# A change to a kernel

A Trainium2 kernel in raw Bass for eight cores. Each change is traced through the code before it is run; then its result is given, and at the end why.

## The inputs

From the reference program:

~~~python
D_MODEL = 1024
BATCH = 16
SEQ = 256
DEPTH = 2
DEC_BATCH = 4
DEC_SEQ = 2048
GRID_W = 64
N_DIR = 2
S5_WIDTH = D_MODEL // 2
S5_GROUP_CH = 16
S5_GROUPS = S5_WIDTH // S5_GROUP_CH
S5_STATE = 64
GLA_WIDTH = D_MODEL // 2
GLA_HEADS = 4
GLA_DV = GLA_WIDTH // GLA_HEADS
GLA_DK = GLA_DV // 2
GLA_KEY_WIDTH = GLA_HEADS * GLA_DK
GLA_GATE_RANK = 16
GLA_GATE_NORM = 16.0
GLA_CHUNK = 32
EPS = 1e-6
IN_WIDTHS = (S5_WIDTH, S5_WIDTH, GLA_KEY_WIDTH, GLA_KEY_WIDTH, GLA_WIDTH, GLA_WIDTH, GLA_GATE_RANK, D_MODEL, D_MODEL)
D_IN = sum(IN_WIDTHS)
def setup_inputs(seed: int = 0) -> dict:
    key = jax.random.key(seed)
    ks = jax.random.split(key, 32)
    nrm = lambda i, shape, s=1.0: s * jax.random.normal(ks[i], shape, jnp.float32)
    d = D_MODEL
    lam_im_base = math.pi * jnp.arange(S5_STATE, dtype=jnp.float32)
    return {
        'x_prompt': nrm(0, (BATCH, SEQ, d)),
        'x_sample': nrm(1, (DEC_BATCH, DEC_SEQ, d)),
        'c': nrm(2, (DEC_BATCH, d)),
        'state_s5_re': nrm(3, (DEC_BATCH, DEPTH, N_DIR, S5_GROUPS, S5_STATE), 0.3),
        'state_s5_im': nrm(4, (DEC_BATCH, DEPTH, N_DIR, S5_GROUPS, S5_STATE), 0.3),
        'state_gla': nrm(5, (DEC_BATCH, DEPTH, N_DIR, GLA_HEADS, GLA_DK, GLA_DV), 0.3),
        'c_ctx': nrm(6, (d,)),
        'norm_g': 1.0 + nrm(7, (DEPTH, d), 0.02),
        'w_mod': nrm(8, (DEPTH, d, 3 * d), d ** -0.5),
        'b_mod': nrm(9, (DEPTH, 3 * d), 0.02),
        'w_in': nrm(10, (DEPTH, d, D_IN), d ** -0.5),
        'gla_wg_up': nrm(11, (DEPTH, N_DIR, GLA_GATE_RANK, GLA_KEY_WIDTH), GLA_GATE_RANK ** -0.5),
        'gla_bg': nrm(12, (DEPTH, N_DIR, GLA_KEY_WIDTH), 0.1),
        'gla_norm_g': 1.0 + nrm(13, (DEPTH, GLA_WIDTH), 0.02),
        's5_lam_re': -0.5 + nrm(14, (DEPTH, N_DIR, S5_GROUPS, S5_STATE), 0.01),
        's5_lam_im': lam_im_base + nrm(15, (DEPTH, N_DIR, S5_GROUPS, S5_STATE), 0.01),
        's5_log_dt': jax.random.uniform(ks[16], (DEPTH, N_DIR, S5_GROUPS), jnp.float32,
                                        math.log(1e-3), math.log(1e-1)),
        's5_b_re': nrm(17, (DEPTH, S5_GROUPS, S5_STATE, S5_GROUP_CH), (2 * S5_GROUP_CH) ** -0.5),
        's5_b_im': nrm(18, (DEPTH, S5_GROUPS, S5_STATE, S5_GROUP_CH), (2 * S5_GROUP_CH) ** -0.5),
        's5_c_re': nrm(19, (DEPTH, S5_GROUPS, S5_GROUP_CH, S5_STATE), S5_STATE ** -0.5),
        's5_c_im': nrm(20, (DEPTH, S5_GROUPS, S5_GROUP_CH, S5_STATE), S5_STATE ** -0.5),
        's5_d': nrm(21, (DEPTH, S5_WIDTH)),
        'w_glu': nrm(22, (DEPTH, S5_WIDTH, S5_WIDTH), S5_WIDTH ** -0.5),
        'b_glu': nrm(23, (DEPTH, S5_WIDTH), 0.02),
        'w_pa': nrm(24, (DEPTH, S5_WIDTH, d), S5_WIDTH ** -0.5),
        'w_pb': nrm(25, (DEPTH, GLA_WIDTH, d), GLA_WIDTH ** -0.5),
        'w_o': nrm(26, (DEPTH, d, d), d ** -0.5),
        'final_norm_g': 1.0 + nrm(27, (d,), 0.02),
    }
~~~

## The kernel

This version passes the check below. Parts that the changes do not touch are left out, as marked.

~~~python
import math
import numpy as np
from contextlib import ExitStack
import concourse.bass as bass
import concourse.mybir as mybir
from concourse.bass_utils import run_bass_kernel_spmd
F32 = mybir.dt.float32
BF16 = mybir.dt.bfloat16
I32 = mybir.dt.int32
AF = mybir.ActivationFunctionType
ALU = mybir.AluOpType
AP = bass.AP
D = 1024
DIN = 4624
DEPTH = 2
NSEG = 8
T = NSEG * 256
NT = T // 128
NTT = T // 512
NR = T // 16
NK = 24
RING = 7
NROW = T // 64
NP = NROW + 64
MAGIC = 12582912.0
TWO_PI = 2.0 * math.pi
class Stream:
    def __init__(self, sem, name, step, known):
        self.sem, self.name, self.step, self.n = sem, name, step, 0
        self.known = known
        self.at = {}
    def inc(self, ins, *key):
        self.n += self.step
        self.at[key] = self.n
        ins.then_inc(self.sem, self.step)
        return ins
    def value(self, key):
        if key in self.at:
            return self.at[key]
        return self.known[self.name][key] if self.known is not None else 1
class Eng:
# ... lines 42 to 44 left out
    def wait_ge(self, st, *key):
        v = st.value(key)
        if self.seen.get(st.name, 0) < v:
            self.i.wait_ge(st.sem, v)
            self.seen[st.name] = v
    def on(self, ins, st, *key):
        v = st.value(key)
        if self.seen.get(st.name, 0) < v:
            ins._wait_ge(st.sem, v)
            self.seen[st.name] = v
        return ins
def build(known=None):
# ... lines 57 to 59 left out
    def stream(name, step=1):
        streams[name] = Stream(es.enter_context(nc.semaphore(name)), name, step, known)
        return streams[name]
    pe, act, dve, pool, sp = Eng(nc.tensor), Eng(nc.scalar), Eng(nc.vector), Eng(nc.gpsimd), Eng(nc.sync)
    def din(name, shape):
        return nc.dram_tensor(name, list(shape), F32, kind="ExternalInput")
    def dout(name, shape):
        return nc.dram_tensor(name, list(shape), F32, kind="ExternalOutput")
# ... lines 68 to 89 left out
    xs_d = nc.dram_tensor("xs_scr", [128, 8 * T], F32, kind="Internal")
    TB_Bt = [nc.dram_tensor("tb_bt%d" % l, [128, 16384], BF16, kind="Internal") for l in range(DEPTH)]
# ... lines 92 to 95 left out
    class Region:
        def __init__(self, start):
            self.top = start
        def __call__(self, name, cols, dt, parts=128):
            off = self.top
            self.top = off + (cols * size[dt] + 31) // 32 * 32
            return nc.alloc_sbuf_tensor_at(name, [parts, cols], dt, offset=off)
    def V(t, rowlen, off, dims, p0=0, np_=128):
        return AP(t, p0 * rowlen + off, [[rowlen, np_]] + [list(d) for d in dims])
# ... lines 105 to 107 left out
    WBF = [keep("wbf%d" % i, 2048, BF16) for i in range(RING)]
# ... lines 109 to 120 left out
    modv = keep("modv", 24, F32)
    gs = keep("gs", 8, F32)
    gate_l = keep("gate_l", 8, F32)
    fng = keep("fng", 8, F32)
# ... lines 125 to 127 left out
    vecs = [keep("vecs%d" % l, 44, F32) for l in range(DEPTH)]
    PH = keep.top
# ... lines 130 to 132 left out
    r = Region(PH)
    XT = [r("xt%d" % i, 8 * 512, F32) for i in range(2)]
    sq0 = r("sq0", 8 * 512, BF16)
    rstd0 = r("rstd0", 512, F32)
    rstmp0 = r("rstmp0", 512, F32)
# ... lines 138 to 142 left out
    pidx = r("pidx", 2 + NP, F32)
    freq = r("freq", 2, F32)
# ... lines 145 to 158 stand in the diff
            b = lambda n, c, dt: r(n + tag, c, dt)
            self.Tz = [b("Tz_m%d" % i, 3072, BF16) for i in range(2)]
# ... lines 161 to 164 left out
            self.Bc = b("Bc", 512, F32)
            self.Cc = b("Cc", 512, F32)
# ... lines 167 to 190 left out
    Bt = r("Bt", 16384, BF16)
# ... lines 192 to 214 left out
    nbg = r("nbg", 4, F32)
# ... lines 216 to 235 left out
    PS = [es.enter_context(nc.psum_tensor("ps%d" % i, [128, 512], F32)) for i in range(8)]
    PSB = [p.bitcast(BF16) for p in PS]
    def hTs(kt, t0, n):
        return hT[:, kt * T + t0: kt * T + t0 + n]
    s_const = stream("const")
# ... lines 241 to 247 stand in the diff
    s_pos = stream("pos")
    s_posa = stream("posa")
    s_xin = [stream("xin_%d" % i, 16) for i in range(2)]
    s_xadd = stream("xadd")
    s_xst = [stream("xst_%d" % i, 16) for i in range(2)]
    s_nsq = stream("nsq")
    s_nmm = stream("nmm")
    s_nrt = stream("nrt")
    s_nre = stream("nre")
    s_nx = stream("nx")
    s_hT = stream("hT_done")
# ... lines 259 to 266 left out
    s_tin = stream("tab_in", 16)
# ... lines 268 to 281 left out
    s_so = stream("s5_out", 16)
# ... lines 283 to 293 left out
    s_nbg = stream("nbg_v")
# ... lines 295 to 317 left out
    s_mm = stream("mg_mm")
    s_ma = stream("mg_a")
# ... lines 320 to 328 stand in the diff
    for b in range(12):
        wblk("mod", 0, b, w_mod_d, 8, b * 256, 256)
    for l in range(DEPTH):
# ... lines 332 to 343 left out
        for part, (wp, mcol) in enumerate(((w_pa_d, 2576), (w_pb_d, 3600))):
            for b in range(4):
                wblk("p%d" % part, l, b, wp, 4, b * 256, 256)
                wblk("m%d" % part, l, b, w_in_d, 8, mcol + b * 256, 256)
                if l + 1 < DEPTH:
                    k = part * 4 + b
                    for i in range(k * 12 // 8, (k + 1) * 12 // 8):
                        wblk("mod", l + 1, i, w_mod_d, 8, i * 256, 256)
        for b in range(4):
            wblk("wo", l, b, w_o_d, 8, b * 256, 256)
# ... lines 354 to 361 stand in the diff
        return w, kt, c0, n
    def w_view(name, l, i):
        w, kt, c0, n = w_shape(name, l, i)
        return WBF[ring[(name, l, i)] % RING][:, 0:kt * n].rearrange("p (k n) -> p k n", k=kt)
    def w_end(name, l, i):
        if name == "mod":
            return s_mod_mm, (l, i)
        if name == "u":
            return s_um, (l, 15)
        if name == "ga":
            return s_gam, (l, i * 2 + 1, NTT - 1)
        if name == "glu":
            return s_lm, (l, 3, NTT - 1)
        if name == "gl":
            return s_glm, (l, NTT - 1)
        if name in ("q", "k"):
            return s_qm, (l, i, name, NTT - 1)
        if name == "v":
# ... lines 380 to 385 stand in the diff
        while issued[0] <= order[(name, l, i)]:
# ... lines 387 to 404 stand in the diff
        if l == 1:
            pool.wait_ge(s_lgm, 0, 1, 1, NTT - 1)
        with nc.allow_non_contiguous_dma(reason="small"):
            s_wgu.inc(pool.i.dma_start(out=wgu.rearrange("r (d n) -> r d n", d=2), in_=wgu_d.ap()[l].rearrange("d r n -> r d n")), l)
    def pe_w(name, l, i):
        pe.wait_ge(s_win[ring[(name, l, i)] % RING], name, l, i)
        return w_view(name, l, i)
# ... lines 412 to 465 left out
        s_par.inc(s.dma_start(out=flags[:], in_=flags_d.ap()), "flags")
        s_par.inc(s.dma_start(out=condT[:], in_=cond_d.ap()), "cond")
        s_par.inc(s.dma_start(out=fng[:], in_=fng_d.ap()), "fng")
# ... lines 469 to 481 left out
    def sp_tab_in_store(l, b, i):
        jq, d, n = b // 2, b % 2, b * 2 + i
        sp.wait_ge(s_ta, l, "stg", b, i)
        dst = AP(TB_Bt[l], (jq * 4 + i * 2) * 1024 + d * 128, [[16384, 128], [256, 8], [1, 128]])
        s_tst[n % 2].inc(sp.i.dma_start(out=dst, in_=V(TAB[l].stg[n % 2], 1024, 0, [[128, 8], [1, 128]])), l, b, i)
    def sp_tab_gt_store(l, b):
        jq, d = b // 2, b % 2
        sp.wait_ge(s_tv, l, "GTc", b)
# ... lines 490 to 494 left out
    def tables_end(eng, l):
        for d in range(2):
            eng.wait_ge(s_tst[d], l, 7, d)
            eng.wait_ge(s_tgo[d], l, 6 + d)
            eng.wait_ge(s_tzo[d], l, 2 + d)
        eng.wait_ge(s_tao, l)
        eng.wait_ge(s_tp, l, "AA")
        eng.wait_ge(s_tm, l, "Z", 7, 1)
    def sp_x(tt):
        if tt >= 2:
            sp.wait_ge(s_hT, 0, tt - 2)
            sp.wait_ge(s_xst[tt % 2], tt - 2)
        src = V(x_d, 8 * T, tt * 512, [[T, 8], [1, 512]])
        s_xin[tt % 2].inc(sp.i.dma_start(out=V(XT[tt % 2], 4096, 0, [[512, 8], [1, 512]]), in_=src), tt)
    def sp_xs(tt):
        sp.wait_ge(s_xadd, tt)
        dst = V(xs_d, 8 * T, tt * 512, [[T, 8], [1, 512]])
        s_xst[tt % 2].inc(sp.i.dma_start(out=dst, in_=V(XT[tt % 2], 4096, 0, [[512, 8], [1, 512]])), tt)
    def sp_tables_in(l):
        s = sp.i
        tables_end(sp, l)
        if l == 0:
            sp.wait_ge(s_hT, 0, NTT - 1)
# ... lines 518 to 528 stand in the diff
    def sp_tables_in2(l):
        sp.wait_ge(s_xm, l, 15)
        for d in range(2):
            s_tin3.inc(sp.i.dma_start(out=GT[d][:], in_=TB_GT[l][d].ap()), l, 1 + d)
    def sp_s5_out(l):
        sp.wait_ge(s_cv, l, "end")
        s_so.inc(sp.i.dma_start(out=s5o_d.ap()[l], in_=E[1][:]), l)
# ... lines 536 to 543 left out
    def sp_gla_out(l, c, k, d):
        si = 2 * d + (k // 2) % 2
# ... lines 546 to 570 stand in the diff
        if b == 0 and l == 1:
            pe.wait_ge(s_lgv, 0, 1, 1, "KE")
            pe.wait_ge(s_ov, 0, 1, 1, NTT - 1)
        for oc in range(2):
            col = b * 2 + oc
            for kt in range(8):
# ... lines 577 to 588 stand in the diff
        pe.wait_ge(s_nsq, l, tt)
        for c in range(8):
            mm = pe.i.matmul(PS[bank][:], onesD[:], sq[:, c * 512:(c + 1) * 512], start=(c == 0), stop=(c == 7))
        s_nmm.inc(mm, l, tt)
    def act_norm_rt(l, tt, rs_tmp, rstd, bank):
        s_nrt.inc(act.on(act.i.activation(rs_tmp[:], PS[bank][:], AF.Ln, bias=eps_t[:, 0:1], scale=1.0), s_nmm, l, tt), l, tt)
        act.wait_ge(s_nrt, l, tt)
# ... lines 596 to 603 stand in the diff
        act.wait_ge(s_mod, l, "gs")
# ... lines 605 to 610 stand in the diff
    def dve_pos():
        dve.wait_ge(s_posa, "freq")
        for c in range(4):
            ins = dve.i.tensor_scalar(pang[:, c * NP:(c + 1) * NP], pidx[:, 2:2 + NP], freq[:, (c % 2):(c % 2) + 1],
                                      (c // 2) * (math.pi / 2), ALU.mult, ALU.add)
        s_pos.inc(ins, "ang")
# ... lines 617 to 620 left out
    def dve_range(st, key, t1, t2, ang):
        st.inc(dve.i.tensor_scalar(t1, ang, 1.0 / TWO_PI, MAGIC, ALU.mult, ALU.add), *key, 1)
        dve.wait_ge(st, *key, 1)
        st.inc(dve.i.tensor_scalar(t1, t1, -MAGIC, None, ALU.add), *key, 2)
        dve.wait_ge(st, *key, 2)
        st.inc(dve.i.scalar_tensor_tensor(t2, t1, -TWO_PI, ang, ALU.mult, ALU.add), *key, 3)
        dve.wait_ge(st, *key, 3)
        st.inc(dve.i.tensor_scalar(t2, t2, -math.pi, math.pi, ALU.max, ALU.min), *key)
    def dve_x(tt):
        xt = XT[tt % 2]
        dve.wait_ge(s_xin[tt % 2], tt)
        dve.wait_ge(s_pos, "pet")
        for h in range(2):
            xv = V(xt, 4096, h * 2048, [[512, 4], [64, 8], [1, 64]])
            if h == 0:
                pv = V(pet, 4 * NP, tt * 8, [[NP, 4], [1, 8], [0, 64]])
            else:
                pv = V(pet, 4 * NP, NROW, [[NP, 4], [0, 8], [1, 64]])
            ins = dve.i.tensor_tensor(xv, xv, pv, ALU.add)
        s_xadd.inc(ins, tt)
    def dve_tables(l):
# ... lines 642 to 650 left out
        for comp, dst in ((0, t.lrd), (1, t.th)):
            op(v.tensor_tensor(V(dst, 32, 0, [[16, 2], [1, 16]]), V(t.lam, 64, comp * 16, [[32, 2], [1, 16]]),
# ... lines 653 to 658 left out
            op(v.tensor_tensor(V(t.mag, W // 2, d * 384, [[NK, 16], [1, NK]]), V(t.lrd, 32, d * 16, [[1, 16], [0, NK]]), kb, ALU.mult), "mag", d)
# ... lines 660 to 672 stand in the diff
        half = [[16, 2], [1, 16]]
        w1, w2 = V(t.Ddg, 512, 0, half), V(t.Ddg, 512, 32, half)
        w3, den = V(t.Ddg, 512, 64, half), V(t.Ddg, 512, 96, half)
        op(v.tensor_scalar(w1, are, -1.0, None, ALU.add), "z1")
        op(v.tensor_tensor(den, lr, lr, ALU.mult), "z2")
        op(v.tensor_tensor(w2, li, li, ALU.mult), "z3")
        op(dve.on(v.tensor_tensor(den, den, w2, ALU.add), s_tv, l, "z3"), "z4")
# ... lines 680 to 682 left out
        op(dve.on(v.tensor_tensor(w2, w2, w3, ALU.add), s_tv, l, "z7"), "z8")
# ... lines 684 to 688 left out
        dve.wait_ge(s_tv, l, "zoh")
# ... lines 690 to 709 stand in the diff
            q = [[m, 4], [16, nk], [1, 16]]
# ... lines 711 to 717 stand in the diff
        def toeplitz(b, g2):
# ... lines 719 to 727 left out
            op(dve.on(v.tensor_tensor(tzv, V(t.Ddg, 512, 0, t128) if d == 0 else tzv, V(t.tz1, 512, 0, t128), ALU.add), s_tv, l, "tz1", b, g2), "tz", b, g2)
            dve.wait_ge(s_tv, l, "tz", b, g2)
        for b in range(9):
            for i in range(2):
                if b < 8:
                    d = b % 2
                    if b >= 2:
                        dve.wait_ge(s_tm, l, "Z", b - 2, 1)
                        if i == 1:
# ... lines 737 to 751 stand in the diff
            act.wait_ge(s_ov, 0, 1, 1, NTT - 1)
            act.wait_ge(s_om, 0, 1, 1, NTT - 1)
        s_ta.inc(act.on(act.i.activation(t.ldt[:], t.ldt[:], AF.Exp), s_par2[l], "all"), l, "dt")
        yield
# ... lines 756 to 758 left out
        yield
        yield
        for b in range(-1, 8):
            for i in range(2):
                if b >= 0:
                    jq, d, n = b // 2, b % 2, b * 2 + i
                    act.wait_ge(s_tm, l, "Bt", b, i)
                    if n >= 2:
                        act.wait_ge(s_tst[n % 2], l, (n - 2) // 2, i)
                    for comp in range(2):
                        ins = act.i.copy(V(t.stg[n % 2], 1024, comp * 64, [[256, 4], [128, 2], [1, 64]]), V(PSB[6], 1024, comp * 128, [[256, 4], [64, 2], [1, 64]]))
# ... lines 770 to 774 left out
    def pe_tables(l):
        t = TAB[l]
        for _ in range(3):
            yield
        for b in range(-1, 8):
            for i in range(2):
                if b >= 0:
                    d = b % 2
                    pe.wait_ge(s_tv, l, "BtT", b)
# ... lines 784 to 792 left out
                    pe.wait_ge(s_tv, l, "GTc", b)
                    pe.wait_ge(s_tv, l, "GTp", b)
# ... lines 795 to 807 left out
    def sp_tables(l):
        for _ in range(3):
            yield
        for b in range(-1, 8):
            for i in range(2):
# ... lines 813 to 818 left out
                yield
        sp_tab_tz_store(l, 3)
        sp.wait_ge(s_tp, l, "AA")
        s_tao.inc(sp.i.dma_start(out=TB_A[l].ap(), in_=TAB[l].AA[:]), l)
# ... lines 823 to 828 stand in the diff
    def pe_u(l):
        if l == 1:
# ... lines 831 to 837 stand in the diff
        wv = [pe_w("u", l, wb) for wb in range(2)]
        pe.wait_ge(s_hT, l, NTT - 1)
        for s in range(16):
            if s >= 8:
                pe.wait_ge(s_uea if s % 2 == 0 else s_uev, l, s - 8)
            for wb in range(2):
                for kt in range(8):
                    mm = pe.i.matmul(PS[s % 8][:, wb * 256:(wb + 1) * 256], V(hT, 8 * T, kt * T + s, [[16, 128]]), wv[wb][:, kt, :], start=(kt == 0), stop=(kt == 7))
# ... lines 846 to 854 left out
    def s5_space(eng, l):
# ... lines 856 to 862 stand in the diff
            tables_end(eng, 0)
            eng.wait_ge(s_tv, 0, "tz", 7, 1)
            eng.wait_ge(s_nx, 0, NTT - 1)
            for tt in range(NTT):
                eng.wait_ge(s_xst[tt % 2], tt)
            eng.wait_ge(s_hT, 0, NTT - 1)
# ... lines 869 to 880 left out
    def pe_x(l):
        pe.wait_ge(s_tin, l)
# ... lines 883 to 911 left out
    def dve_chain(l):
# ... lines 913 to 919 left out
        if l == 1:
            dve.wait_ge(s_so, 0)
# ... lines 922 to 961 left out
    def pe_ga(l):
        for q in range(16):
            oc, tt = q // 4, q % 4
            wv = pe_w("ga", l, oc // 2)
# ... lines 966 to 972 left out
    def act_ga(l, q):
        oc, tt = q // 4, q % 4
        act.wait_ge(s_gam, l, oc, tt)
# ... lines 976 to 1028 left out
    def pe_glu(l):
        wv = pe_w("glu", l, 0)
        pe.wait_ge(s_yte, l, 3, 1)
        for q in range(16):
            oc, tt = q // 4, q % 4
# ... lines 1034 to 1038 left out
    def act_glu(l):
        for q in range(16):
            oc, tt = q // 4, q % 4
            act.wait_ge(s_lm, l, oc, tt)
# ... lines 1043 to 1045 left out
    def dve_glu(l):
        for q in range(16):
            oc, tt = q // 4, q % 4
            o = oc * T + tt * 512
            sg_ = sgtA[q % 2]
            s_lv.inc(dve.on(dve.i.tensor_tensor(sg_[:], yT[:, o:o + 512], sg_[:], ALU.mult), s_la, l, oc, tt), l, "t", q)
            s_lv.inc(dve.on(dve.i.tensor_tensor(ya[:, o:o + 512], ya[:, o:o + 512], sg_[:], ALU.mult), s_lv, l, "t", q), l, oc, tt)
    def pe_gla_in(l):
        wv = pe_w("gl", l, 0)
        for tt in range(NTT):
            pe.wait_ge(s_la, l, 2 + tt // 4, tt % 4)
            for kt in range(8):
                mm = pe.i.matmul(PS[tt][0:16, :], wv[:, kt, :], hTs(kt, tt * 512, 512), start=(kt == 0), stop=(kt == 7))
            s_glm.inc(mm, l, tt)
    def act_gla_in(l):
        act.wait_ge(s_lv, l, 3, NTT - 1)
# ... lines 1062 to 1069 stand in the diff
            pe.wait_ge(s_oa, l, 0, 1, NTT - 1, "rt")
            pe.wait_ge(s_ov, l, 0, 1, NTT - 1)
        for which in ("q", "k"):
            wv = pe_w(which, l, c)
            for tt in range(NTT):
# ... lines 1075 to 1079 left out
                for kt in range(8):
                    mm = pe.i.matmul(PS[g][:], wv[:, kt, :], hTs(kt, tt * 512, 512), start=(kt == 0), stop=(kt == 7))
                s_qm.inc(mm, l, c, which, tt)
                g += 1
        wv = pe_w("v", l, c)
# ... lines 1085 to 1099 left out
        for tt in range(NTT):
            s_qe.inc(act.on(act.i.mul(QF[:, tt * 512:(tt + 1) * 512], PS[tt][:], 0.125), s_qm, l, c, "q", tt), l, c, "q", tt)
        for tt in range(NTT):
# ... lines 1103 to 1108 left out
        for tt in range(NTT):
# ... lines 1110 to 1124 left out
    def act_prep(l, c):
        a = act.i
        act.wait_ge(s_nbg, l)
# ... lines 1128 to 1136 left out
        for tt in range(NTT):
# ... lines 1138 to 1208 left out
                    s_sv.inc(dve.on(v.tensor_tensor(Tn[:], PS[b][:, 0:128], GEXT[d][:], ALU.add), s_gx[d], l, c), l, c, "T", k, d)
                else:
                    keep_ = EBF[d] if k % 2 == 0 else EBL[d]
                    s_sv.inc(dve.on(v.scalar_tensor_tensor(Tn[:], Tc[:], keep_[:, pv:pv + 1], PS[b][:, 0:128], ALU.mult, ALU.add), s_sv, l, c, "T", k - 1, d), l, c, "T", k, d)
# ... lines 1213 to 1256 left out
        for i, (h2, tt) in enumerate(items):
# ... lines 1258 to 1277 left out
        for i, (h2, tt) in enumerate(items):
# ... lines 1279 to 1300 left out
        for i, (h2, tt) in enumerate(items):
# ... lines 1302 to 1307 left out
    def pe_gb(l):
        pe.wait_ge(s_oa, l, 1, 1, NTT - 1, "rt")
        pe.wait_ge(s_ov, l, 1, 1, NTT - 1)
        for q in range(16):
            oc, tt = q // 4, q % 4
            wv = pe_w("gb", l, oc // 2)
# ... lines 1314 to 1319 left out
    def act_gb(l):
        for q in range(16):
            oc, tt = q // 4, q % 4
            act.wait_ge(s_gbm, l, oc, tt)
# ... lines 1324 to 1326 left out
    def dve_gb(l):
        for q in range(16):
            oc, tt = q // 4, q % 4
            o = oc * T + tt * 512
            s_gbv.inc(dve.on(dve.i.tensor_tensor(yb[:, o:o + 512], yb[:, o:o + 512], GBT[q % 2][:], ALU.mult), s_gba, l, oc, tt), l, oc, tt)
    MERGE = [(part, b, oc2, tt) for part in range(2) for b in range(4) for oc2 in range(2) for tt in range(NTT)]
# ... lines 1333 to 1335 left out
    def pe_merge(l):
        tab = pe_tables(1) if l == 0 else iter(())
        pe.wait_ge(s_gbv, l, 3, NTT - 1)
        pe.wait_ge(s_gba, l, 3, NTT - 1)
        for q, (part, b, oc2, tt) in enumerate(MERGE):
            wp, wm = pe_w("p%d" % part, l, b), pe_w("m%d" % part, l, b)
            if q >= 2:
                pe.wait_ge(s_mv, l, *MERGE[q - 2])
            src = ya if part == 0 else yb
            b1, b2 = PS[(q % 2) * 2], PS[(q % 2) * 2 + 1]
            for kt in range(8):
                pe.i.matmul(b1[:], wm[:, kt, oc2 * 128:(oc2 + 1) * 128], hTs(kt, tt * 512, 512), start=(kt == 0), stop=(kt == 7))
            for kt in range(4):
                mm = pe.i.matmul(b2[:], wp[:, kt, oc2 * 128:(oc2 + 1) * 128], src[:, kt * T + tt * 512: kt * T + (tt + 1) * 512], start=(kt == 0), stop=(kt == 3))
            s_mm.inc(mm, l, part, b, oc2, tt)
            if l == 0:
                if q % 3 == 0:
                    step(tab)
                if (oc2, tt) == (1, NTT - 1):
                    for i in mod_of(part, b):
                        pe_mod(1, i)
        drain(tab)
    def act_merge(l):
# ... lines 1359 to 1445 stand in the diff
        pool_wgu(0)
        pool_tables(0)
        for l in range(DEPTH):
# ... lines 1449 to 1452 left out
            pool_w("wo", l, 3)
    def prog_sp():
        sp_params()
# ... lines 1456 to 1465 stand in the diff
            tab = sp_tables(1) if l == 0 else iter(())
            sp_tables_in2(l)
            sp_s5_out(l)
            sp_gext(l, 0)
            for c in range(2):
                for k in range(1, NT, 2):
                    for d in range(2):
                        sp_gla_out(l, c, k, d)
                if c == 0:
# ... lines 1475 to 1489 stand in the diff
                for k in range(1, NT, 2):
                    for d in range(2):
# ... lines 1492 to 1504 stand in the diff
            pe_x(l)
            pe_ga(l)
# ... lines 1507 to 1517 left out
    def prog_act():
        act.wait_ge(s_const, "all")
        act.wait_ge(s_par, "all")
        s_scond.inc(act.i.activation(scond[:], condT[:], AF.Silu))
# ... lines 1522 to 1535 stand in the diff
            act_x(l)
            act_chain(l)
# ... lines 1538 to 1547 left out
            act_wo(l)
    def prog_dve():
# ... lines 1550 to 1564 stand in the diff
            dve_x_ev(l)
            dve_chain(l)
# ... lines 1567 to 1583 left out
def make_core_inputs(inputs, core):
# ... lines 1585 to 1606 left out
    if is_sample:
        for comp, key in enumerate(("state_s5_re", "state_s5_im")):
            st = np.asarray(inputs[key][b], f)
            st = st.reshape(DEPTH, 2, 16, 2, 64)
            st = st.transpose(0, 3, 4, 1, 2).reshape(DEPTH, 128, 2, 16)
# ... lines 1612 to 1665 left out
~~~

## The check

Each version is built for the chip and then run in the instruction-level simulator with its race detector on. The run must end, and the outputs must be finite and agree with the reference within bounds. A version can fail by a data race, a semaphore race, a deadlock, NaN or inf, wrong values, a read of memory that it has not written, or a refusal by the build. The simulator fills memory that was never written with NaN and refuses most reads of bytes that still belong to an earlier tile. The race detector takes semaphore waits and drains, with what follows from them, as order. Queue order serves between TensorE's matmuls and transposes, except in the row-tile case below; on another engine it does not order a compute instruction's write after an earlier compute instruction's read, whatever the distance. It also counts as data races, when nothing orders them, two engines on one PSUM bank and 32-partition quadrant, reads included; two matmuls from different row tiles of one tiling mode into one bank and quadrant; and two Pool instructions in which different Q7 cores both read or both write the same 16 partitions, the cores being counted from each operand's start partition. A wait on an engine's compute instruction covers its earlier compute instructions. Most reads of SBUF or PSUM bytes last written under another tensor's name are refused, padding included.

## Change 1, to the kernel above

~~~diff
--- before.py
+++ after.py
@@ -145,14 +145,16 @@
     tab0_start = r.top
     r = Region(ya_r.top)
     mg = r("mg", 8 * T, BF16)
-    sg = r("sg", 512, F32)
+    SG = [r("sg%d" % i, 512, F32) for i in range(2)]
     tAb = r("tAb", 512, F32)
     tab1_start = r.top
-    wo = r("wo", 8192, BF16)
-    XO = [r("xo%d" % i, 8 * 512, F32) for i in range(2)]
+    XO = [None] + [r("xo%d" % i, 8 * 512, F32) for i in range(1, NTT)]
     sq1 = r("sq1", 8 * 512, BF16)
     rstd1 = r("rstd1", 512, F32)
     rstmp1 = r("rstmp1", 512, F32)
+    r = Region(PH)
+    XO[0] = r("xo0", 8 * 512, F32)
+    XN = r("xn", 8 * 512, F32)
     class Tab:
         def __init__(self, start, tag):
             r = Region(start)
@@ -241,7 +243,6 @@
     s_par = stream("par", 16)
     s_par2 = [stream("par2_%d" % l, 16) for l in range(DEPTH)]
     s_win = [stream("win_%d" % i, 16) for i in range(RING)]
-    s_wo = [stream("wo_in%d" % i, 16) for i in range(4)]
     s_scond = stream("scond")
     s_mod_mm = stream("mod_mm")
     s_mod = stream("mod")
@@ -320,9 +321,8 @@
     s_mv = stream("mg_v")
     s_wom = stream("wo_mm")
     s_wov = stream("wo_v")
-    s_xo = [stream("xo_in%d" % i, 16) for i in range(2)]
-    s_xos = [stream("xo_st%d" % i, 16) for i in range(2)]
-    s_fin = stream("fin_a")
+    s_xo = [stream("xo_in%d" % i, 16) for i in range(NTT)]
+    s_xos = [stream("xo_st%d" % i, 16) for i in range(NTT)]
     blocks = []
     def wblk(name, l, i, w, kt, c0, n):
         blocks.append((name, l, i, w, kt, c0, n))
@@ -354,8 +354,7 @@
     order = {(n, l, i): wi for wi, (n, l, i, *_) in enumerate(blocks)}
     ring = {}
     for key in order:
-        if key[0] != "wo":
-            ring[key] = len(ring)
+        ring[key] = len(ring)
     ring_key = {v: k for k, v in ring.items()}
     def w_shape(name, l, i):
         _, _, _, w, kt, c0, n = blocks[order[(name, l, i)]]
@@ -380,6 +379,8 @@
             return s_qm, (l, i, "v", NT - 1)
         if name == "gb":
             return s_gbm, (l, i * 2 + 1, NTT - 1)
+        if name == "wo":
+            return s_wom, (l, NTT - 1, i * 2 + 1)
         return s_mm, (l, int(name[1]), i, 1, NTT - 1)
     issued = [0]
     def pool_w(name, l, i):
@@ -387,18 +388,11 @@
             nm, ll, ii, w, kt, c0, n = blocks[issued[0]]
             issued[0] += 1
             src = w.ap()[ll][:, c0:c0 + n].rearrange("(k p) n -> p k n", p=128)
-            if nm == "wo":
-                if ii == 0:
-                    pool.wait_ge(s_mm, ll, 1, 3, 1, NTT - 1)
-                    if ll == 0:
-                        tables_end(pool, 1)
-                dst, st = V(wo, 8192, ii * 256, [[1024, 8], [1, 256]]), s_wo[ii]
-            else:
-                rj = ring[(nm, ll, ii)]
-                if rj >= RING:
-                    used, key = w_end(*ring_key[rj - RING])
-                    pool.wait_ge(used, *key)
-                dst, st = WBF[rj % RING][:, 0:kt * n].rearrange("p (k n) -> p k n", k=kt), s_win[rj % RING]
+            rj = ring[(nm, ll, ii)]
+            if rj >= RING:
+                used, key = w_end(*ring_key[rj - RING])
+                pool.wait_ge(used, *key)
+            dst, st = WBF[rj % RING][:, 0:kt * n].rearrange("p (k n) -> p k n", k=kt), s_win[rj % RING]
             with nc.allow_non_contiguous_dma(reason="weight block"):
                 st.inc(pool.i.dma_start(out=dst, in_=src), nm, ll, ii)
     def pool_wgu(l):
@@ -518,11 +512,12 @@
             for tt in range(NTT):
                 sp.wait_ge(s_xst[tt % 2], tt)
         else:
+            sp.wait_ge(s_wom, 0, NTT - 1, 7)
             sp.wait_ge(s_hT, 1, NTT - 1)
-            sp.wait_ge(s_wom, 0, NTT - 1, 7)
+        s_tin.inc(s.dma_start(out=Bt[:], in_=TB_Bt[l].ap()), l)
+        if l == 1:
             for tt in range(NTT):
-                sp.wait_ge(s_xos[tt % 2], 0, tt)
-        s_tin.inc(s.dma_start(out=Bt[:], in_=TB_Bt[l].ap()), l)
+                sp.wait_ge(s_xos[tt], 0, tt)
         s_tin2.inc(s.dma_start(out=AAs[:], in_=TB_A[l].ap()), l, 0)
         s_tin2.inc(s.dma_start(out=EX[:], in_=s5ext_d.ap()[l]), l)
         s_tin3.inc(s.dma_start(out=Tz[:], in_=TB_Tz[l].ap()), l, 0)
@@ -546,25 +541,28 @@
         sp.wait_ge(s_gp, l, c, k, d)
         s_so2[si].inc(sp.i.dma_start(out=glao_d.ap()[l, k // 2, d, c], in_=SX[si][:]), l, c, k, d)
     def sp_xo(l, tt):
-        if tt >= 2:
-            sp.wait_ge(s_xos[tt % 2], l, tt - 2)
-            if l == 0:
-                sp.wait_ge(s_hT, 1, tt - 2)
-        elif l == 0:
-            sp.wait_ge(s_xst[tt], NTT - 2 + tt)
-            tables_end(sp, 1)
+        if l == 0:
+            if tt == 0:
+                for q in range(NTT):
+                    sp.wait_ge(s_xst[q % 2], q)
+            else:
+                tables_end(sp, 1)
+        else:
+            sp.wait_ge(s_xos[tt], 0, tt)
+        if tt == 0:
+            sp.wait_ge(s_mm, l, 0, 3, 1, NTT - 1)
         else:
             sp.wait_ge(s_mm, l, 1, 0, 0, 0)
         src = V(xs_d, 8 * T, tt * 512, [[T, 8], [1, 512]])
-        s_xo[tt % 2].inc(sp.i.dma_start(out=V(XO[tt % 2], 4096, 0, [[512, 8], [1, 512]]), in_=src), l, tt)
+        s_xo[tt].inc(sp.i.dma_start(out=V(XO[tt], 4096, 0, [[512, 8], [1, 512]]), in_=src), l, tt)
     def sp_xos(l, tt):
         last = l == DEPTH - 1
         if last:
-            sp.wait_ge(s_fin, l, tt)
+            sp.wait_ge(s_nx, l + 1, tt)
         else:
             sp.wait_ge(s_wov, l, tt, 7)
         dst = V(y_d if last else xs_d, 8 * T, tt * 512, [[T, 8], [1, 512]])
-        s_xos[tt % 2].inc(sp.i.dma_start(out=dst, in_=V(XO[tt % 2], 4096, 0, [[512, 8], [1, 512]])), l, tt)
+        s_xos[tt].inc(sp.i.dma_start(out=dst, in_=V(XO[tt], 4096, 0, [[512, 8], [1, 512]])), l, tt)
     def pe_mod(l, b):
         wv = pe_w("mod", l, b)
         pe.wait_ge(s_scond)
@@ -577,12 +575,14 @@
                 mm = pe.i.matmul(PS[7][:, col:col + 1], wv[:, kt, oc * 128:(oc + 1) * 128], scond[:, kt:kt + 1], start=(kt == 0), stop=(kt == 7))
         s_mod_mm.inc(mm, l, b)
     def dve_mod(l):
-        dve.wait_ge(s_mod_mm, l, 11)
+        dve.wait_ge(s_mod_mm, l, 7)
         dve.wait_ge(s_par, "all")
         if l == 1:
             dve.wait_ge(s_hT, 0, NTT - 1)
-        s_mod.inc(dve.i.tensor_tensor(modv[:], PS[7][:, 0:24], vecs[l][:, 0:24], ALU.add), l, "mod")
+        s_mod.inc(dve.i.tensor_tensor(modv[:, 0:16], PS[7][:, 0:16], vecs[l][:, 0:16], ALU.add), l, "mod")
         s_mod.inc(dve.on(dve.i.scalar_tensor_tensor(gs[:], modv[:, 8:16], 1.0, vecs[l][:, 24:32], ALU.add, ALU.mult), s_mod, l, "mod"), l, "gs")
+    def dve_mod_gate(l):
+        s_mod.inc(dve.on(dve.i.tensor_tensor(modv[:, 16:24], PS[7][:, 16:24], vecs[l][:, 16:24], ALU.add), s_mod_mm, l, 11), l, "gate")
     def act_norm_sq(l, tt, xt, sq):
         s_nsq.inc(act.i.activation(sq[:], xt[:], AF.Square), l, tt)
     def pe_norm(l, tt, sq, bank):
@@ -596,8 +596,8 @@
         if tt >= 1:
             act.wait_ge(s_nx, l, tt - 1)
         s_nre.inc(act.i.activation(rstd[:], rs_tmp[:], AF.Exp, scale=-0.5), l, tt)
-    def dve_norm(l, tt, xt, rstd):
-        s_nx.inc(dve.on(dve.i.tensor_tensor(V(xt, 4096, 0, [[512, 8], [1, 512]]), V(xt, 4096, 0, [[512, 8], [1, 512]]),
+    def dve_norm(l, tt, xt, rstd, out):
+        s_nx.inc(dve.on(dve.i.tensor_tensor(V(out, 4096, 0, [[512, 8], [1, 512]]), V(xt, 4096, 0, [[512, 8], [1, 512]]),
                                      V(rstd, 512, 0, [[0, 8], [1, 512]]), ALU.mult), s_nre, l, tt), l, tt)
     def act_norm_out(l, tt, xt):
         act.wait_ge(s_nx, l, tt)
@@ -605,6 +605,8 @@
         for c in range(8):
             ins = act.i.activation(hTs(c, tt * 512, 512), xt[:, c * 512:(c + 1) * 512], AF.Identity, bias=modv[:, c:c + 1], scale=gs[:, c:c + 1])
         s_hT.inc(ins, l, tt)
+    FRONT = [("x", 0), ("x", 1), ("S", 2), ("pm", 0), ("n", 0), ("n", 1), ("S", 4), ("mod", 0), ("h", 0), ("h", 1), ("S", 3), ("x", 2), ("x", 3), ("S", 1),
+             ("n", 2), ("n", 3), ("h", 2), ("h", 3), ("S", 20), ("gate", 0)]
     def act_pos():
         s_posa.inc(act.on(act.i.activation(freq[:], pidx[:, 0:2], AF.Exp, scale=-math.log(10000.0) / 256.0), s_const, "pidx"), "freq")
         s_posa.inc(act.on(act.i.activation(pet[:], pt2[:], AF.Sin), s_pos, "rr"), "sin")
@@ -660,13 +662,13 @@
         op(dve.on(v.tensor_scalar(V(t.ang, W, 384, [[768, 2], [1, 384]]), V(t.ang, W, 0, [[768, 2], [1, 384]]), math.pi / 2, None, ALU.add), s_tv, l, "mag", 1), "ang2")
         dve.wait_ge(s_tv, l, "ang2")
         dve_range(s_tv, (l, "rr"), t.tA[:], t.tB[:], t.ang[:])
-        yield
+        yield "slot"
         dve.wait_ge(s_ta, l, "sc")
         for comp in range(2):
             op(v.tensor_tensor(V(t.apw, W, comp * 384, [[768, 2], [1, 384]]), V(t.sc, W, (1 - comp) * 384, [[768, 2], [1, 384]]),
                                V(t.mag, W // 2, 0, [[384, 2], [1, 384]]), ALU.mult), "apw" if comp else "apw0")
         dve.wait_ge(s_tv, l, "apw")
-        yield
+        yield "slot"
         two = [[32, 2], [1, 16]]
         lr, li = V(t.lam, 64, 0, two), V(t.lam, 64, 16, two)
         are, aim = V(t.apw, W, 8, [[768, 2], [NK, 16]]), V(t.apw, W, 384 + 8, [[768, 2], [NK, 16]])
@@ -690,20 +692,24 @@
         def cmul(key, o_re, o_im, a_re, a_im, b_re, b_im, q1, q2, neg):
             op(v.tensor_tensor(q1, a_re, b_re, ALU.mult), *key, 1)
             op(v.tensor_tensor(q2, a_im, b_im, ALU.mult), *key, 2)
+            yield
             op(dve.on(v.tensor_tensor(o_re, q1, q2, ALU.subtract), s_tv, l, *key, 2), *key, 3)
             op(dve.on(v.tensor_tensor(q1, a_re, b_im, ALU.mult), s_tv, l, *key, 3), *key, 4)
+            yield
             op(v.tensor_tensor(q2, a_im, b_re, ALU.mult), *key, 5)
             if neg:
                 op(dve.on(v.scalar_tensor_tensor(o_im, q1, -1.0, q2, ALU.mult, ALU.subtract), s_tv, l, *key, 5), *key)
             else:
                 op(dve.on(v.tensor_tensor(o_im, q1, q2, ALU.add), s_tv, l, *key, 5), *key)
             dve.wait_ge(s_tv, l, *key)
+            yield
         for d in range(2):
             sq16 = [[16, 16], [1, 16]]
-            cmul(("bbar", d), V(t.bbar, 1024, d * 512, sq16), V(t.bbar, 1024, d * 512 + 256, sq16),
+            for _ in cmul(("bbar", d), V(t.bbar, 1024, d * 512, sq16), V(t.bbar, 1024, d * 512 + 256, sq16),
                  V(t.zoh, 64, d * 32, [[1, 16], [0, 16]]), V(t.zoh, 64, d * 32 + 16, [[1, 16], [0, 16]]),
-                 V(t.Bc, 512, 0, sq16), V(t.Bc, 512, 256, sq16), V(t.p1, 1024, 0, sq16), V(t.p2, 1024, 0, sq16), False)
-        yield
+                 V(t.Bc, 512, 0, sq16), V(t.Bc, 512, 256, sq16), V(t.p1, 1024, 0, sq16), V(t.p2, 1024, 0, sq16), False):
+                pass
+        yield "slot"
         def table(name, b, dst, nk, k0, ks, src, srl, soff, neg):
             jq, d = b // 2, b % 2
             m = nk * 16
@@ -711,7 +717,7 @@
             a = [[NK, 4], [ks, nk], [0, 16]]
             c = [[16, 4], [0, nk], [1, 16]]
             o = [[2 * m, 4], [16, nk], [1, 16]]
-            cmul((name, b), V(dst, 8 * m, 0, o), V(dst, 8 * m, m, o),
+            yield from cmul((name, b), V(dst, 8 * m, 0, o), V(dst, 8 * m, m, o),
                  V(t.apw, W, d * 768 + jq * 4 * NK + 7 + k0, a), V(t.apw, W, d * 768 + 384 + jq * 4 * NK + 7 + k0, a),
                  V(src, srl, soff + jq * 64, c), V(src, srl, soff + 256 + jq * 64, c),
                  V(t.p1, 1024, 0, q), V(t.p2, 1024, 0, q), neg)
@@ -737,15 +743,15 @@
                             dve.wait_ge(s_tgo[d], l, b - 2)
                     if i == 0:
                         k0, ks = (15, -1) if d == 0 else (0, 1)
-                        table("BtT", b, t.BtT[d], 16, k0, ks, t.bbar, 1024, d * 512, False)
+                        yield from table("BtT", b, t.BtT[d], 16, k0, ks, t.bbar, 1024, d * 512, False)
+                        k0, ks = (-7, 1) if d == 0 else (0, -1)
+                        yield from table("GTp", b, t.GTp[d], 8, k0, ks, t.Cc, 512, 0, True)
                     else:
                         k0, ks = (1, 1) if d == 0 else (16, -1)
-                        table("GTc", b, t.GTc[d], 16, k0, ks, t.Cc, 512, 0, True)
-                        k0, ks = (-7, 1) if d == 0 else (0, -1)
-                        table("GTp", b, t.GTp[d], 8, k0, ks, t.Cc, 512, 0, True)
+                        yield from table("GTc", b, t.GTc[d], 16, k0, ks, t.Cc, 512, 0, True)
                 if b >= 1:
                     toeplitz(b - 1, i)
-                yield
+                yield "slot"
     def act_tables(l):
         t = TAB[l]
         if l == 1:
@@ -823,6 +829,10 @@
     def step(gen, n=1):
         for _ in range(n):
             next(gen, None)
+    def slots(gen, n=1):
+        for _ in range(n):
+            while next(gen, "slot") != "slot":
+                pass
     def drain(gen):
         for _ in gen:
             pass
@@ -831,7 +841,7 @@
             pe.wait_ge(s_nrt, 1, NTT - 1)
             pe.wait_ge(s_wov, 0, NTT - 1, 7)
         else:
-            pe.wait_ge(s_mod, 0, "gs")
+            pe.wait_ge(s_mod, 0, "gate")
             pe.wait_ge(s_tv, 0, "tz", 7, 1)
             pe.wait_ge(s_ta, 0, "off", 7, 1)
             pe.wait_ge(s_nrt, 0, NTT - 1)
@@ -856,7 +866,7 @@
         if l == 1:
             eng.wait_ge(s_wom, 0, NTT - 1, 7)
             for tt in range(NTT):
-                eng.wait_ge(s_xos[tt % 2], 0, tt)
+                eng.wait_ge(s_xos[tt], 0, tt)
             eng.wait_ge(s_nx, 1, NTT - 1)
             eng.wait_ge(s_hT, 1, NTT - 1)
         else:
@@ -1062,8 +1072,7 @@
         for tt in range(NTT):
             s_gle.inc(act.on(act.i.copy(GL[0:16, tt * 512:(tt + 1) * 512], PS[tt][0:16, :]), s_glm, l, tt), l, tt)
     def dve_gla_in(l):
-        dve.wait_ge(s_so, l)
-        s_nbg.inc(dve.i.tensor_scalar(nbg[:], vecs[l][:, 36:40], -1.0, None, ALU.mult), l)
+        s_nbg.inc(dve.on(dve.i.tensor_scalar(nbg[:], vecs[l][:, 36:40], -1.0, None, ALU.mult), s_so, l), l)
     def pe_qkv(l, c):
         g = 0
         if c == 1:
@@ -1359,87 +1368,88 @@
         tab = act_tables(1) if l == 0 else iter(())
         for q, (part, b, oc2, tt) in enumerate(MERGE):
             act.wait_ge(s_mm, l, part, b, oc2, tt)
-            if q >= 1:
-                act.wait_ge(s_mv, l, *MERGE[q - 1])
-            s_ma.inc(act.i.activation(sg[:], PS[(q % 2) * 2][:], AF.Sigmoid), l, part, b, oc2, tt)
+            if q >= 2:
+                act.wait_ge(s_mv, l, *MERGE[q - 2])
+            s_ma.inc(act.i.activation(SG[q % 2][:], PS[(q % 2) * 2][:], AF.Sigmoid), l, part, b, oc2, tt)
             if l == 0:
                 if q % 3 == 0:
                     step(tab)
         drain(tab)
     def dve_merge(l):
         tab = dve_tables(1) if l == 0 else iter(())
-        if l == 0:
-            dve.wait_ge(s_hT, 0, NTT - 1)
-        s_mv.inc(dve.i.tensor_copy(gate_l[:], modv[:, 16:24]), l, "gate")
+        s_mv.inc(dve.on(dve.i.tensor_copy(gate_l[:], modv[:, 16:24]), s_mod, l, "gate"), l, "gate")
         dve.wait_ge(s_mv, l, "gate")
         for q, (part, b, oc2, tt) in enumerate(MERGE):
             ps2 = PS[(q % 2) * 2 + 1]
             o = (b * 2 + oc2) * T + tt * 512
-            dve.wait_ge(s_ma, l, part, b, oc2, tt)
             if part == 0:
-                s_mv.inc(dve.i.tensor_tensor(mg[:, o:o + 512], sg[:], ps2[:], ALU.mult), l, part, b, oc2, tt)
+                s_mv.inc(dve.on(dve.i.tensor_tensor(mg[:, o:o + 512], SG[q % 2][:], ps2[:], ALU.mult), s_ma, l, part, b, oc2, tt), l, part, b, oc2, tt)
             else:
                 if q > 32:
                     dve.wait_ge(s_mv, l, "add", q - 1)
-                s_mv.inc(dve.i.tensor_tensor(tAb[:], sg[:], ps2[:], ALU.mult), l, part, b, oc2, tt)
+                s_mv.inc(dve.on(dve.i.tensor_tensor(tAb[:], SG[q % 2][:], ps2[:], ALU.mult), s_ma, l, part, b, oc2, tt), l, part, b, oc2, tt)
                 s_mv.inc(dve.on(dve.i.tensor_tensor(mg[:, o:o + 512], mg[:, o:o + 512], tAb[:], ALU.add), s_mv, l, part, b, oc2, tt), l, "add", q)
-            if l == 0 and q % 3 == 0:
-                step(tab)
+            if l == 0:
+                if q % 3 == 0:
+                    whole = False
+                for _ in range(3 if q % 3 < 2 else 20):
+                    if not whole:
+                        whole = next(tab, "slot") == "slot"
         drain(tab)
         if l == 0:
             dve_mod(1)
+            dve_mod_gate(1)
     def pe_wo(l):
         if l == 0:
             pe.wait_ge(s_tv, 1, "tz", 7, 1)
             pe.wait_ge(s_ta, 1, "off", 7, 1)
+        wv = [pe_w("wo", l, b) for b in range(4)]
         for tt in range(NTT + 1):
             if tt < NTT:
                 for oc in range(8):
                     q = tt * 8 + oc
-                    pe.wait_ge(s_wo[oc // 2], "wo", l, oc // 2)
                     if q >= 6:
                         pe.wait_ge(s_wov, l, (q - 6) // 8, (q - 6) % 8)
                     else:
                         pe.wait_ge(s_mv, l, "add", 63)
                     for kt in range(8):
-                        mm = pe.i.matmul(PS[q % 6][:], wo[:, kt * 1024 + oc * 128: kt * 1024 + (oc + 1) * 128], mg[:, kt * T + tt * 512: kt * T + (tt + 1) * 512], start=(kt == 0), stop=(kt == 7))
+                        mm = pe.i.matmul(PS[q % 6][:], wv[oc // 2][:, kt, (oc % 2) * 128:(oc % 2 + 1) * 128], mg[:, kt * T + tt * 512: kt * T + (tt + 1) * 512], start=(kt == 0), stop=(kt == 7))
                     s_wom.inc(mm, l, tt, oc)
             if tt >= 1:
                 if tt >= 3:
                     pe.wait_ge(s_nrt, l + 1, tt - 3)
                 elif l == 0:
-                    pe.wait_ge(s_mod, 1, "mod")
+                    pe.wait_ge(s_mod, 1, "gate")
                 pe_norm(l + 1, tt - 1, sq1, 6 + (tt - 1) % 2)
     def dve_wo(l):
         for tt in range(NTT + 1):
             if tt < NTT:
-                xo = XO[tt % 2]
-                dve.wait_ge(s_xo[tt % 2], l, tt)
+                xo = XO[tt]
+                dve.wait_ge(s_xo[tt], l, tt)
                 for oc in range(8):
                     q = tt * 8 + oc
-                    dve.wait_ge(s_wom, l, tt, oc)
                     xs = xo[:, oc * 512:(oc + 1) * 512]
-                    s_wov.inc(dve.i.scalar_tensor_tensor(xs, PS[q % 6][:], gate_l[:, oc:oc + 1], xs, ALU.mult, ALU.add), l, tt, oc)
+                    s_wov.inc(dve.on(dve.i.scalar_tensor_tensor(xs, PS[q % 6][:], gate_l[:, oc:oc + 1], xs, ALU.mult, ALU.add), s_wom, l, tt, oc), l, tt, oc)
             if tt >= 1:
-                if l == 0:
-                    dve.wait_ge(s_xos[(tt - 1) % 2], l, tt - 1)
-                dve_norm(l + 1, tt - 1, XO[(tt - 1) % 2], rstd1)
+                if l < DEPTH - 1:
+                    if tt >= 2:
+                        dve.wait_ge(s_hT, l + 1, tt - 2)
+                    dve_norm(l + 1, tt - 1, XO[tt - 1], rstd1, XN)
+                else:
+                    dve.wait_ge(s_nre, l + 1, tt - 1)
+                    for c in range(8):
+                        xs = XO[tt - 1][:, c * 512:(c + 1) * 512]
+                        ins = dve.i.scalar_tensor_tensor(xs, xs, fng[:, c:c + 1], rstd1[:], ALU.mult, ALU.mult)
+                    s_nx.inc(ins, l + 1, tt - 1)
     def act_wo(l):
         for tt in range(NTT):
-            xo = XO[tt % 2]
             act.wait_ge(s_wov, l, tt, 7)
             if tt >= 1:
                 act.wait_ge(s_nmm, l + 1, tt - 1)
-            act_norm_sq(l + 1, tt, xo, sq1)
+            act_norm_sq(l + 1, tt, XO[tt], sq1)
             act_norm_rt(l + 1, tt, rstmp1, rstd1, 6 + tt % 2)
             if l < DEPTH - 1:
-                act_norm_out(l + 1, tt, xo)
-            else:
-                act.wait_ge(s_nx, l + 1, tt)
-                for c in range(8):
-                    xs = xo[:, c * 512:(c + 1) * 512]
-                    ins = act.i.activation(xs, xs, AF.Copy, scale=fng[:, c:c + 1])
-                s_fin.inc(ins, l, tt)
+                act_norm_out(l + 1, tt, XN)
     def prog_pool():
         pool_consts()
         pool_w("mod", 0, 7)
@@ -1456,10 +1466,14 @@
         sp_x(0)
         sp_x(1)
         tab = sp_tables(0)
-        for tt in range(NTT):
-            sp_xs(tt)
-            if tt >= 1 and tt + 1 < NTT:
-                sp_x(tt + 1)
+        step(tab, 3)
+        for what, n in FRONT:
+            if what == "x":
+                sp_xs(n)
+            elif what == "h" and n + 2 < NTT:
+                sp_x(n + 2)
+            elif what == "S":
+                step(tab, n)
         drain(tab)
         for l in range(DEPTH):
             sp_tables_in(l)
@@ -1475,15 +1489,17 @@
                     sp_gext(l, 1)
             if l == 0:
                 sp_tab_params(1)
+                step(tab, 12)
+                sp_xo(l, 0)
                 drain(tab)
-            sp_xo(l, 0)
-            sp_xo(l, 1)
+            else:
+                sp_xo(l, 0)
+            for tt in range(1, NTT):
+                sp_xo(l, tt)
             for tt in range(NTT):
                 sp_xos(l, tt)
-                if tt + 2 < NTT:
-                    sp_xo(l, tt + 2)
         for tt in range(NTT):
-            sp.wait_ge(s_xos[tt % 2], DEPTH - 1, tt)
+            sp.wait_ge(s_xos[tt], DEPTH - 1, tt)
         for l in range(DEPTH):
             sp.wait_ge(s_so, l)
             for c in range(2):
@@ -1492,13 +1508,24 @@
                         sp.wait_ge(s_so2[2 * d + (k // 2) % 2], l, c, k, d)
     def prog_pe():
         pe.wait_ge(s_const, "all")
-        for b in range(12):
-            pe_mod(0, b)
         tab = pe_tables(0)
-        for tt in range(NTT):
-            if tt >= 2:
-                pe.wait_ge(s_nrt, 0, tt - 2)
-            pe_norm(0, tt, sq0, 2 + tt % 2)
+        step(tab, 3)
+        for what, n in FRONT:
+            if what == "pm":
+                for b in range(4):
+                    pe_mod(0, b)
+            elif what == "mod":
+                for b in range(4, 8):
+                    pe_mod(0, b)
+            elif what == "gate":
+                for b in range(8, 12):
+                    pe_mod(0, b)
+            elif what == "n":
+                if n >= 2:
+                    pe.wait_ge(s_nrt, 0, n - 2)
+                pe_norm(0, n, sq0, 2 + n % 2)
+            elif what == "S":
+                step(tab, n)
         drain(tab)
         for l in range(DEPTH):
             pe_u(l)
@@ -1522,14 +1549,17 @@
         act_pos()
         tab = act_tables(0)
         step(tab, 3)
-        for tt in range(NTT):
-            xt = XT[tt % 2]
-            act.wait_ge(s_xadd, tt)
-            if tt >= 1:
-                act.wait_ge(s_nmm, 0, tt - 1)
-            act_norm_sq(0, tt, xt, sq0)
-            act_norm_rt(0, tt, rstmp0, rstd0, 2 + tt % 2)
-            act_norm_out(0, tt, xt)
+        for what, n in FRONT:
+            if what == "n":
+                act.wait_ge(s_xadd, n)
+                if n >= 1:
+                    act.wait_ge(s_nmm, 0, n - 1)
+                act_norm_sq(0, n, XT[n % 2], sq0)
+                act_norm_rt(0, n, rstmp0, rstd0, 2 + n % 2)
+            elif what == "h":
+                act_norm_out(0, n, XT[n % 2])
+            elif what == "S":
+                step(tab, n)
         drain(tab)
         for l in range(DEPTH):
             act_u(l)
@@ -1550,15 +1580,19 @@
         dve.wait_ge(s_const, "all")
         dve_pos()
         tab = dve_tables(0)
-        step(tab, 3)
-        dve_x(0)
-        dve_x(1)
-        dve_mod(0)
-        for tt in range(NTT):
-            dve.wait_ge(s_xst[tt % 2], tt)
-            dve_norm(0, tt, XT[tt % 2], rstd0)
-            if tt + 2 < NTT:
-                dve_x(tt + 2)
+        slots(tab, 3)
+        for what, n in FRONT:
+            if what == "x":
+                dve_x(n)
+            elif what == "mod":
+                dve_mod(0)
+            elif what == "gate":
+                dve_mod_gate(0)
+            elif what == "n":
+                dve.wait_ge(s_xst[n % 2], n)
+                dve_norm(0, n, XT[n % 2], rstd0, XT[n % 2])
+            elif what == "S":
+                slots(tab, n)
         drain(tab)
         for l in range(DEPTH):
             dve_u(l)
~~~

### Trace

1. The hunks in order.
 - Buffers: `sg` becomes `SG[0..1]`; the `wo` buffer goes; `XO` becomes four tiles, with `XO[0]` and a new `XN` placed at `PH`.
 - Semaphores: `s_wo` and `s_fin` go; `s_xo` and `s_xos` get one stream per tile.
 - Weights: "wo" joins the ring `WBF`, with a `w_end` entry; the old `pool_w` branch and its waits go.
 - SP: the `Bt` load moves before the `s_xos` waits; `sp_xo` and `sp_xos` get new waits.
 - Modulation: `dve_mod` waits for block 7 and reads `PS[7]` columns 0 to 15; `dve_mod_gate` reads columns 16 to 23.
 - `dve_norm` takes an output tile; `FRONT` gives the order of the front phase on four engines.
 - Tables: `cmul` becomes a generator, yields are marked "slot", and `GTp` moves to i == 0.
 - Waits: `pe_u` waits for "gate"; `s5_space` follows the new streams; `dve_gla_in` puts its wait on the instruction.
 - Merge and output: `SG` alternates, table steps are finer, `dve_mod_gate(1)` follows `dve_mod(1)`, and the output phase uses `XO[tt]`, `XN` and a fused final scale.

2. `SG`. ACT at trip q writes `SG[q % 2]` after `s_mv` of `MERGE[q - 2]`. At q=2 the reader of `SG[0]` was DVE trip 0, whose increment is that wait. At q=63 it is trip 61. PSUM banks come as pairs 0/1 and 2/3, and PE waits for the same q-2. DVE waits on `s_ma` on the instruction, and `s_ma` follows `s_mm`. The reuse is closed.

3. The ring for "wo". Does a slot get reloaded while PE reads it? `w_end` gives `s_wom, (l, NTT - 1, i * 2 + 1)`, the last matmul of tile 3 with columns of block i (oc = 2i+1). `pe_wo` takes four views at once, and RING is 7, so none of the four needs another's release. Their own loads wait on p, m and mod blocks that PE has used before `pe_wo`. No cycle arises.

4. Front phase, deadlock question. Pool first issues mod blocks 0 to 7; block 7 reuses slot 0 and needs `s_mod_mm` (0,0). PE reaches "pm" after three table steps and "S" 2, where b = -1 and the `if b >= 0` parts are skipped; the rest of those steps is left out. Then blocks 0 to 3 run, and block 7 is let in before `pool_tables(0)`. DVE "mod" comes after S 4 and needs block 7, which PE does after its own S 4. ACT "h" 0 comes after that. SP loads tile 2 at "h" 0 on `s_hT`, ahead of DVE "x" 2. Blocks 8 to 11 are needed only at "gate", last. The printed waits show no loop.

5. `PS[7]` in layer 0. DVE reads columns 0 to 15 after block 7, and PE writes columns 16 to 23 of the same bank in "gate". Can these overlap? Between them PE runs `pe_norm` for tile 2 with `pe.wait_ge(s_nsq, l, tt)`. That Square is on ACT behind "h" 0, which has `act.wait_ge(s_mod, l, "gs")`. The "gs" instruction itself waits for "mod", the reader of `PS[7]`. So PE block 8 comes after the read. Then `dve_mod_gate(0)` waits for block 11, and `pe_u` waits for "gate". Layer 0 is ordered.

6. `PS[7]` in layer 1. The calls are `dve_mod(1)` then `dve_mod_gate(1)`, after `drain(tab)` at the end of `dve_merge(0)`. The wait is now `dve.wait_ge(s_mod_mm, l, 7)`. PE issues layer 1 blocks in `pe_merge` at `(oc2, tt) == (1, NTT - 1)`, through `mod_of(part, b)`. That function is left out, but the weight order gives the blocks: k = part*4 + b, from k*12//8 to (k+1)*12//8. For k=0 that is block 0; for k=5, blocks 7 and 8; for k=6, block 9; for k=7, blocks 10 and 11. The last pair follows `s_mm.inc` of q=63.

7. Does another wait put DVE after blocks 10 and 11? DVE trip 63 waits on `s_ma`, which waits on `s_mm` of q=63. That increment is on the merge matmul before the two `pe_mod` calls. `dve.wait_ge(s_hT, 0, NTT - 1)` is old. `s_par` concerns loads.

8. Do the tables close it through `drain(tab)`? PE steps its generator at q = 0, 3, ..., 63, which is 22 steps. `pe_tables` has 3 + 9*2 = 21 yields, if the left-out lines hold none beyond the usual one per i, so the 22nd step ends it. At q=63 the step stands before the `pe_mod` loop. Every PE table instruction, with its `s_tm` increment, then precedes block 10. A wait by DVE on tables, or on ACT, which only follows those, covers PE only up to there.

9. Is the opposite order given, DVE's read before PE's write? `pe_mod` waits for its weights, for `s_scond`, and for layer 1 only at b == 0 for two old streams. The Pool load of block 10 or 11 waits on a ring slot, released by a PE increment seven blocks earlier. None names `s_mod` of layer 1. `pe.wait_ge(s_mod, 1, "gate")` stands in `pe_wo`, later.

10. So the `tensor_tensor` reading `PS[7][:, 0:16]` and the matmuls writing `PS[7][:, 20:24]` have no order. Columns are disjoint, but the bank is the same and both span all four quadrants. The Trainium skill's PSUM page states that a TensorE write with a VectorE access to one bank and quadrant collides whether or not the columns are disjoint. `dve_mod_gate(1)` does wait for block 11, but it stands after this read.

11. `GTp` moved to i == 0. Could it overwrite the table of b-2 too early? `dve.wait_ge(s_tm, l, "Z", b - 2, 1)` stands ahead of both i, and PE waits for `GTp` b before the Z work. No fault is found in the printed lines.

12. `XN` and `XO`. DVE writes `XN` for tile tt-1 after `s_hT` of tt-2, the previous reader. `XO[tt]` is no longer normalised in place in layer 0, so DVE's `dve_norm` there needs no wait for the store. In layer 1 the in-place scale waits on `s_nre`, which ACT issues after its Square, and the last of eight increments `s_nx`. `rstd1` is rewritten only after `s_nx` of tt-1. What lies at `PH` beside `XO[0]` and `XN` during the merge is left out; the wait for the end of part 0 suggests `ya`.

13. `gate_l` is copied from `modv[:, 16:24]` with its wait on "gate", and `dve.wait_ge(s_mv, l, "gate")` precedes the rewrite in `dve_mod_gate(1)`. This closes.

14. Weighing. The front phase orders the shared bank by way of ACT, but the merge does not: the weaker wait for block 7 lets DVE read bank 7 while PE may write blocks 10 and 11. A detector that takes only waits and drains, with what follows from them, as order between two engines should report this on any schedule. The values themselves would be right in the simulator. No earlier certain failure was found. The forecast is a PSUM bank race between PE and DVE at `dve_mod(1)`.

Verdict before the run: it fails with a data race (chance of passing: 7 in 100).

### Result

The version failed with a data race.

~~~text
PsumBankConflict: PSUM bank conflict (core 0): DVE READ(ps7) and the earlier PE WRITE(ps7) both use PSUM bank 7, partitions 0-31, and nothing orders them: the earlier instruction is PE instruction #4128 and engine DVE is only synchronized with PE instructions through #4096.
Prior Instruction I-9262 :  PE Matmult out=[dt.float32@ps7_set+23:[[512, 128], [1, 1]]] in=[dt.bfloat16@scond_62_set+7:[[8, 128], [1, 1]], dt.bfloat16@wbf4_48_set+1920:[[2048, 128], [1, 128]]] start_tensor_calc=False stop_tensor_calc=True tile_size=(128, 128) tile_position=(0, 0)  update:S[mod_mm]++1
Current Instruction I-1860 : DVE TensorTensor out=[dt.float32@modv_63_set:[[24, 128], [1, 16]]] in=[dt.float32@ps7_set:[[512, 128], [1, 16]], dt.float32@vecs1_71_set:[[44, 128], [1, 16]]] op=AluOpType.add  update:S[mod]++1
~~~

## Trying a fix

Steps 6, 7 and 10 found this fault. PE #4128 writes `ps7` column 23, block 11's last; #4096, as far as DVE is synchronized, lies 32 earlier, matching 2 blocks of 16 matmuls. Layer 1 needs its wait on block 11 back; layer 0 can keep block 7.

~~~diff
--- before.py
+++ after.py
@@ -576,5 +576,5 @@
         s_mod_mm.inc(mm, l, b)
     def dve_mod(l):
-        dve.wait_ge(s_mod_mm, l, 7)
+        dve.wait_ge(s_mod_mm, l, 7 if l == 0 else 11)
         dve.wait_ge(s_par, "all")
         if l == 1:
~~~

With the wait for block 11, every layer 1 modulation matmul is finished before DVE reads `PS[7]`, and the next write there follows `s_mod` "gate". PE reaches blocks 10 and 11 without `s_mod` of layer 1, so no cycle is seen. The remaining risk is a fault hidden behind this one: the `Bt` load now precedes the `s_xos` waits, and the place of `Bt` relative to `XO` is left out. A pass is likely. Chance of passing: 82 in 100.

The patched version failed with a data race.

~~~text
RaceCondition: Single-core race (core 0)
WRITE(sq1_93) without proper synchronization with prior op READ(GTc1_1_154) that updates tab_go1 to 128, but this WRITE only waited on tab_go1 >= 112. The prior op is SDMA packets on HWDGE queue of SP (qSPDynamicHW) engines 0,1,2,3,4,5,6,7,8,9,10,11,12,13,14,15 (#120 on engine 0).
Prior Instruction I-13486 :  SP DMACopy out=[dt.bfloat16@tb_gt1_1_set+6144:[[8192, 128], [1, 2048]]] in=[dt.bfloat16@GTc1_1_154_set:[[2048, 128], [1, 2048]]] queue=qSPDynamicHW mode=Copy oob_is_err=True cce_op=AluOpType.bypass single_packet=False ant_dge_precooked=True  update:S[tab_go1]+=16
Current Instruction I-3753 : ACT Activation out=[dt.bfloat16@sq1_93_set:[[4096, 128], [1, 4096]]] in=[dt.float32@xo0_96_set:[[4096, 128], [1, 4096]], 0, 1, 0] func=ActivationFunctionType.Square  update:S[nsq]++1
~~~

### A second try, on top of the first

The `PS[7]` conflict is gone; a fault that it hid now shows. `sq1` lies in the space of the layer 1 tables, here `GTc1_1`. The store of block 7 raises `tab_go1` to 128 (four stores a layer, 16 each); ACT's Square of `xo0` was only behind 112, block 5. `tables_end(sp, 1)` used to precede tile 0's load, so the chain `s_xo`, `s_wov`, ACT carried it. Change 1 puts `XO[0]` at `PH`, and `sp_xo` calls `tables_end` only from tile 1; the Pool's call went with the old "wo" branch. A repair has to put the table stores before ACT's first write of `sq1`. Waiting in ACT keeps the early load of `XO[0]`, and covers `rstmp1` and `rstd1`, which ACT writes next. `XO[1]` to `XO[3]` keep their SP wait.

~~~diff
--- before.py
+++ after.py
@@ -1443,4 +1443,6 @@
                     s_nx.inc(ins, l + 1, tt - 1)
     def act_wo(l):
+        if l == 0:
+            tables_end(act, 1)
         for tt in range(NTT):
             act.wait_ge(s_wov, l, tt, 7)
~~~

`tables_end(act, 1)` waits for every table store of layer 1 before ACT writes `sq1`, `rstmp1` or `rstd1`. SP issues those stores in `step(tab, 12)` and `drain(tab)` without waiting on `act_wo`, and ACT has drained its own tables, so no cycle appears. Two placements stay unseen: `Bt`, loaded before the `s_xos` waits, may overlap `XO`, and in layer 1 `XO[1]` covers space loaded earlier than before. A pass is more likely than not. Chance of passing: 77 in 100.

The patched version passed the check.

The run confirms both waits: the block 11 wait orders DVE's read of `PS[7]`, and `tables_end(act, 1)` orders the `GTc1_1` store before ACT's Square (the patched version was not run on a chip). Both faults are cured. Layer 1 gives up reading columns 0 to 15 before the later blocks; layer 0 and the early load of `XO[0]` keep theirs. `tables_end(sp, 1)` before tile 0 would serve only with that load moved behind `drain(tab)`. Where `sp_xo(l, 0)` now stands, after `step(tab, 12)`, SP has not yet issued the last table stores, and it would wait for its own later instructions. `Bt` and `XO[1]` raised no report.

## Why change 1 failed

The rule for the first fault is by bank and 32-partition quadrant, stated by the Trainium skill's PSUM page: disjoint columns do not help. Before the change, the wait for block 11 in both layers protected the read.

The second fault turns on reused SBUF: a DMA store must have finished reading before another tensor's data goes there, and a wait for an earlier store's count does not cover a later one. The load of `XO[0]` used to carry that order.

On a chip the same page reports an error and mostly wrong read data for overlapping accesses, so harm is possible whenever the two meet in time (not run).

The trace in hindsight. Steps 6, 7, 9 and 10 decided the first fault, and they hold.

Step 8's "the 22nd step ends it" rested on 21 yields in partly left-out lines; step 6 took block numbers from the weight order, since `mod_of` is left out. The first message agrees with both.

Step 5 found layer 0 ordered through ACT's "gs" wait and the Square of tile 2. The patched version passed with layer 0 unchanged, which bears that out.

Step 12 followed `XO` and `XN` but not `sq1`. It did not ask what order the old load of tile 0, behind `tables_end(sp, 1)`, had given to ACT's first write into the table space. That is where the second fault lay.

To carry over. When a wait is weakened because a consumer now reads only part of a PSUM bank, check in every layer that calls it whether the matmuls no longer awaited still write that bank and quadrant, even in other columns. When a load moves to other space and drops a wait, check which later writes had relied on that wait through it.
